# Offset start counts for the attention and expert-loop semaphores, and a separate semaphore for finished scatters

A Trainium2 kernel in raw Bass, reviewed for correctness before it was run.

## The reference

~~~python
import math
import jax, jax.numpy as jnp
from jax import lax
import numpy as np
D_MODEL = 1024
BATCH = 1
SEQ = 1024
DEPTH = 1
CHUNK = 64
POOL_WIDTH = D_MODEL // 2
POOL_WINDOWS = (2, 4, 8, 16)
N_POOL_GROUPS = len(POOL_WINDOWS)
POOL_GROUP = POOL_WIDTH // N_POOL_GROUPS
ATTN_WIDTH = D_MODEL - POOL_WIDTH
HEAD_DIM = 64
N_HEADS = ATTN_WIDTH // HEAD_DIM
Q_BLOCK = 128
IN_WIDTH = POOL_WIDTH + 3 * ATTN_WIDTH + N_HEADS
N_EXPERTS = 32
TOP_K = 4
D_EXPERT = D_MODEL
SWIGLU_LIMIT = 7.0
SWIGLU_ALPHA = 1.702
EXPERT_BLOCK = 128
RMS_EPS = 1e-5
kernel_name = 'hybrid_pool_fox_moe_block'
def rms_norm(x, g):
    xf = x.astype(jnp.float32)
    y = xf * lax.rsqrt(jnp.mean(xf * xf, axis=-1, keepdims=True) + RMS_EPS)
    return (y * g.astype(jnp.float32)).astype(x.dtype)
def pool_mixer(u, w_pool, pool_scale):
    B, S, _ = u.shape
    uf = u.astype(jnp.float32)
    cs = jnp.cumsum(uf, axis=1)
    t = jnp.arange(S)
    outs = []
    for gi, w in enumerate(POOL_WINDOWS):
        sl = slice(gi * POOL_GROUP, (gi + 1) * POOL_GROUP)
        c = cs[:, :, sl]
        lower = jnp.pad(c[:, :S - w], ((0, 0), (w, 0), (0, 0)))
        cnt = jnp.minimum(t + 1, w).astype(jnp.float32)
        outs.append((c - lower) / cnt[None, :, None] - uf[:, :, sl])
    p = jnp.stack(outs, axis=2).astype(u.dtype)
    y = jnp.einsum('bsgc,gcd->bsgd', p, w_pool).reshape(B, S, POOL_WIDTH)
    return y * pool_scale
def forgetting_attention(q, k, v, log_f):
    B, H, S, Dh = q.shape
    c = jnp.cumsum(log_f, axis=-1)
    kf = k.astype(jnp.float32)
    key_pos = jnp.arange(S)
    scale = HEAD_DIM ** -0.5
    def block(i):
        start = i * Q_BLOCK
        qb = lax.dynamic_slice_in_dim(q, start, Q_BLOCK, axis=2).astype(jnp.float32)
        cb = lax.dynamic_slice_in_dim(c, start, Q_BLOCK, axis=2)
        logits = jnp.einsum('bhqd,bhkd->bhqk', qb, kf) * scale + cb[..., :, None] - c[..., None, :]
        q_pos = start + jnp.arange(Q_BLOCK)
        mask = key_pos[None, :] <= q_pos[:, None]
        logits = jnp.where(mask, logits, -jnp.inf)
        p = jax.nn.softmax(logits, axis=-1)
        return jnp.einsum('bhqk,bhkd->bhqd', p.astype(v.dtype), v)
    out = lax.map(block, jnp.arange(S // Q_BLOCK))
    return jnp.moveaxis(out, 0, 2).reshape(B, H, S, Dh)
def clamped_swiglu(a):
    x_glu, x_lin = a[..., :D_EXPERT], a[..., D_EXPERT:]
    x_glu = jnp.minimum(x_glu, SWIGLU_LIMIT)
    x_lin = jnp.clip(x_lin, -SWIGLU_LIMIT, SWIGLU_LIMIT)
    return x_glu * jax.nn.sigmoid(SWIGLU_ALPHA * x_glu) * (x_lin + 1.0)
def moe_ffn(h, w_router, b_router, w_up, b_up, w_down, b_down):
    B, S, D = h.shape
    T = B * S
    hf = h.reshape(T, D)
    logits = (hf @ w_router).astype(jnp.float32) + b_router.astype(jnp.float32)
    top_vals, top_idx = lax.top_k(logits, TOP_K)
    gates = jax.nn.softmax(top_vals, axis=-1)
    n_assign = T * TOP_K
    flat_e = top_idx.reshape(-1).astype(jnp.int32)
    flat_tok = jnp.arange(n_assign, dtype=jnp.int32) // TOP_K
    order = jnp.argsort(flat_e)
    sorted_e = flat_e[order]
    sorted_tok = flat_tok[order]
    sorted_gate = gates.reshape(-1)[order]
    counts = jnp.bincount(flat_e, length=N_EXPERTS)
    starts = jnp.cumsum(counts) - counts
    padded = (counts + EXPERT_BLOCK - 1) // EXPERT_BLOCK * EXPERT_BLOCK
    pad_ends = jnp.cumsum(padded)
    pad_starts = pad_ends - padded
    dest = pad_starts[sorted_e] + (jnp.arange(n_assign, dtype=jnp.int32) - starts[sorted_e])
    n_rows = n_assign + N_EXPERTS * EXPERT_BLOCK
    n_blocks = n_rows // EXPERT_BLOCK
    row_tok = jnp.full((n_rows,), T, jnp.int32).at[dest].set(sorted_tok)
    row_gate = jnp.zeros((n_rows,), jnp.float32).at[dest].set(sorted_gate)
    block_e = jnp.minimum(
        jnp.searchsorted(pad_ends, jnp.arange(n_blocks) * EXPERT_BLOCK, side='right'),
        N_EXPERTS - 1)
    h_pad = jnp.concatenate([hf, jnp.zeros((1, D), hf.dtype)], axis=0)
    xs = h_pad[row_tok].reshape(n_blocks, EXPERT_BLOCK, D)
    def expert_block(args):
        xb, e = args
        a = xb @ w_up[e] + b_up[e]
        return clamped_swiglu(a) @ w_down[e] + b_down[e]
    ys = lax.map(expert_block, (xs, block_e)).reshape(n_rows, D)
    contrib = ys.astype(jnp.float32) * row_gate[:, None]
    out = jax.ops.segment_sum(contrib, row_tok, num_segments=T + 1)[:T]
    return out.reshape(B, S, D).astype(h.dtype)
def setup_inputs(seed: int = 0) -> dict:
    key = jax.random.key(seed)
    ks = jax.random.split(key, 16)
    f32 = jnp.float32
    L = DEPTH
    def nrm(k, shape, scale):
        return jax.random.normal(k, shape, f32) * scale
    return {
        'x': nrm(ks[0], (BATCH, SEQ, D_MODEL), 1.0),
        'g_mix': 1.0 + nrm(ks[1], (L, D_MODEL), 0.05),
        'w_in': nrm(ks[2], (L, D_MODEL, IN_WIDTH), D_MODEL ** -0.5),
        'b_forget': 2.0 + nrm(ks[3], (L, N_HEADS), 0.5),
        'w_pool': nrm(ks[4], (L, N_POOL_GROUPS, POOL_GROUP, POOL_GROUP), POOL_GROUP ** -0.5),
        'pool_scale': 1.0 + nrm(ks[5], (L, POOL_WIDTH), 0.1),
        'w_out': nrm(ks[6], (L, D_MODEL, D_MODEL), D_MODEL ** -0.5),
        'g_ffn': 1.0 + nrm(ks[7], (L, D_MODEL), 0.05),
        'w_router': nrm(ks[8], (L, D_MODEL, N_EXPERTS), D_MODEL ** -0.5),
        'b_router': nrm(ks[9], (L, N_EXPERTS), 0.01),
        'w_up': nrm(ks[10], (L, N_EXPERTS, D_MODEL, 2 * D_EXPERT), D_MODEL ** -0.5),
        'b_up': nrm(ks[11], (L, N_EXPERTS, 2 * D_EXPERT), 0.01),
        'w_down': nrm(ks[12], (L, N_EXPERTS, D_EXPERT, D_MODEL), D_EXPERT ** -0.5),
        'b_down': nrm(ks[13], (L, N_EXPERTS, D_MODEL), 0.01),
        'g_final': 1.0 + nrm(ks[14], (D_MODEL,), 0.05),
    }
def reference(x, g_mix, w_in, b_forget, w_pool, pool_scale, w_out, g_ffn,
              w_router, b_router, w_up, b_up, w_down, b_down, g_final):
    B, S, D = x.shape
    for l in range(DEPTH):
        h = rms_norm(x, g_mix[l])
        proj = h @ w_in[l]
        o = POOL_WIDTH
        u = proj[..., :o]
        q = proj[..., o:o + ATTN_WIDTH]
        k = proj[..., o + ATTN_WIDTH:o + 2 * ATTN_WIDTH]
        v = proj[..., o + 2 * ATTN_WIDTH:o + 3 * ATTN_WIDTH]
        f_logit = proj[..., o + 3 * ATTN_WIDTH:]
        to_heads = lambda t: t.reshape(B, S, N_HEADS, HEAD_DIM).transpose(0, 2, 1, 3)
        log_f = jax.nn.log_sigmoid(f_logit.astype(jnp.float32) + b_forget[l].astype(jnp.float32))
        log_f = log_f.transpose(0, 2, 1)
        y_pool = pool_mixer(u, w_pool[l], pool_scale[l])
        y_attn = forgetting_attention(to_heads(q), to_heads(k), to_heads(v), log_f)
        y_attn = y_attn.transpose(0, 2, 1, 3).reshape(B, S, ATTN_WIDTH)
        x = x + jnp.concatenate([y_pool, y_attn], axis=-1) @ w_out[l]
        h2 = rms_norm(x, g_ffn[l])
        x = x + moe_ffn(h2, w_router[l], b_router[l], w_up[l], b_up[l], w_down[l], b_down[l])
    return rms_norm(x, g_final)
_drawn_inputs = setup_inputs
def setup_inputs(seed=0):
    import zlib
    import numpy as np
    out = dict(_drawn_inputs(seed))
    spreads = {}
    factors = {'b_up': 8.0, 'b_down': 8.0}
    for name, (base, spread) in spreads.items():
        noise = np.random.default_rng([zlib.crc32(name.encode()), seed]).standard_normal(out[name].shape)
        drawn = base * np.exp(spread * noise) if base else spread * noise
        out[name] = __import__('jax').numpy.asarray(drawn.astype(out[name].dtype))
    for name, factor in factors.items():
        out[name] = (out[name] * factor).astype(out[name].dtype)
    return out
~~~

## The kernel before

This version passed the check below.

Parts that the change does not touch are left out, as marked.

~~~python
from contextlib import ExitStack
import numpy as np
import concourse.bass as bass
from concourse import mybir
F32 = mybir.dt.float32
F32R = mybir.dt.float32r
BF16 = mybir.dt.bfloat16
I32 = mybir.dt.int32
U32 = mybir.dt.uint32
ALU = mybir.AluOpType
ACT = mybir.ActivationFunctionType
AX = mybir.AxisListType
P = 128
D = 1024
S = 1024
KT = D // P
NT = S // P
PW = 512
NG = 4
PAD = 16
AW = 512
HD = 64
NH = AW // HD
NE = 32
TOPK = 4
EPS = 1e-5
LIMIT = 7.0
ALPHA = 1.702
NEG = -1.0e30
CW = 512
HW_ = 256
RAW = 3
RING = 4
PRO_PIECES = 12
SLOTS = 192
MAX_ITEMS = 53
ITEMS = 56
NCH = 6
NPC = 2 * NCH
WIDTHS = (128, 160, SLOTS)
ROW = D + NE
# ... lines 42 to 54 left out
def build(nc, x, g_mix, w_in, b_forget, w_pool, pool_scale, w_out, g_ffn, w_router, b_router,
          w_up, b_up, w_down, b_down, g_final, ident_in, out, phases=9, dbg=None):
    ctx = ExitStack()
    with ctx:
        def sem(name):
            return ctx.enter_context(nc.semaphore(name))
        x_rows = x.rearrange("b s d -> (b s) d")
        out_rows = out.rearrange("b s d -> (b s) d")
        qk_d = nc.dram_tensor("qk_d", [4, AW, S], F32).ap()
        v_d = nc.dram_tensor("v_d", [S, NH, 2, HD], F32).ap()
        negc_d = nc.dram_tensor("negc_d", [2, NH, S], F32).ap()
        yp_d = nc.dram_tensor("yp_d", [PW, S], F32).ap()
        h2g_d = nc.dram_tensor("h2g_d", [S, ROW], F32).ap()
        acc_d = nc.dram_tensor("acc_d", [S, D], F32).ap()
# ... lines 69 to 83 left out
        ps = ctx.enter_context(nc.psum_tensor("ps", [P, 8 * 512], F32))
# ... lines 85 to 139 left out
        NV, NQK, NU = 16, 16, 8
        GRP = NV + NQK + NU
        SPLIT_AT = {NT: 4, NV: 5, NV + 4: 6, NV + 8: 7}
# ... lines 143 to 168 left out
        with nc.Block() as block:
# ... lines 170 to 190 left out
            def _(pool):
# ... lines 192 to 195 left out
                for n in range(NV + NQK):
                    pool.wait_ge(s_gl, n + 1)
                    for part in range(2):
                        if n < NV:
                            pc, i = divmod(n, NT)
                            dst = v_d[i * P:(i + 1) * P, 4 * pc:4 * pc + 4, part, :]
                            src = stage[n % 2][part][:, 0:HW_].rearrange("p (h d) -> p h d", h=4)
                        else:
                            ft, half = divmod(n - NV, 2)
                            dst = qk_d[2 * (ft // 4) + part, (ft % 4) * P:(ft % 4 + 1) * P, half * 512:half * 512 + 512]
                            src = stage[n % 2][part][:]
                        pool.dma_start(dst, src.bitcast(F32)).then_inc(s_st[n % 2], 16)
                pool.wait_ge(s_st[0], 16 * (NV + NQK))
# ... lines 209 to 229 left out
            def forget_act(act):
# ... lines 231 to 240 left out
                act.wait_ge(s_fv, 5)
                for part, t in enumerate((nhi, nlo)):
                    act.dma_start(negc_d[part], t[:].bitcast(F32)).then_inc(s_nc, 16)
            POOL_DONE = []
            done = 3
# ... lines 246 to 468 left out
        QA = [m.take(f"qa{i}", [P, S], F32R) for i in range(2)]
        KA = [m.take(f"ka{i}", [P, S], F32R) for i in range(2)]
        QB = [m.take(f"qb{i}", [P, S], F32R) for i in range(2)]
        KB = [m.take(f"kb{i}", [P, S], F32R) for i in range(2)]
        VV = [m.take(f"vv{i}", [P, NT, P], F32R) for i in range(2)]
# ... lines 474 to 482 left out
        QT = 2 * NT
        NB = [1] * 4 + [2] * 4
        TB = 2 * sum(NB)
        first_bank = [sum(NB[:i]) for i in range(NT)]
        s_ld = [sem(f"head_landed{i}") for i in range(2)]
        s_on = sem("attn_consts")
# ... lines 489 to 492 left out
        s_Pn = sem("prob_normed")
        s_T = sem("prob_transposed")
        s_Th = sem("pt_hi_done")
        s_Tl = sem("pt_lo_done")
# ... lines 497 to 499 left out
        with nc.Block() as block:
# ... lines 501 to 514 left out
                load_head(1, 1)
                with sp.Fori(0, NH // 2 - 1) as j:
                    for s in range(2):
                        sp.wait_ge(s_O, 8 * j + 2 + 4 * (s + 1))
                        load_head(2 * j + 2 + s, s)
            @block.gpsimd
            def _(pool):
                pool.memset(onesf[:], 1.0).then_inc(s_on, 1)
                pool.memset(maskb[:], 0.0).then_inc(s_on, 1)
                pool.wait_ge(s_on, 2)
                pool.affine_select(out=maskb[:], in_=maskb[:], pattern=[[-1, P]], compare_op=ALU.is_ge,
                                   fill=NEG, base=0, channel_multiplier=1).then_inc(s_on, 1)
                with pool.Fori(0, NH // 2) as j:
                    for n in range(QT):
                        qi = n % NT
                        pool.wait_ge(s_rr, QT * j + n + 1)
                        w = (qi + 1) * P
                        pool.tensor_tensor(pr[n % 2][:, 0:w], pr[n % 2][:, 0:w], rrs[:, n:n + 1].to_broadcast([P, w]),
                                           ALU.mult).then_inc(s_Pn, 1)
            @block.scalar
            def _(act):
                act.sem_inc(s_P, 2)
                act.wait_ge(s_on, 3)
                for s in range(2):
                    act.activation(QB[s][HD:P], onesf[HD:P], ACT.Copy).then_inc(s_on, 1)
                with act.Fori(0, NH // 2) as j:
                    def exp(n):
                        w = (n % NT + 1) * P
                        act.wait_ge(s_nm, QT * j + n + 1)
                        act.wait_ge(s_T, TB * j + 2 + (first_bank[(n - 2) % NT] + NB[(n - 2) % NT]
                                                       + (TB // 2) * ((n - 2) // NT)))
                        src = psum2[n % 2][:, 0:w]
                        act.activation(pr[n % 2][:, 0:w], src, ACT.Exp, bias=nmx[:, n:n + 1],
                                       accum_out=rsm[:, n:n + 1]).then_inc(s_P, 1)
                    def pt_hi(n):
                        h2, qi = divmod(n, NT)
                        g = n // 2
                        for b in range(NB[qi]):
                            tb = (TB // 2) * h2 + first_bank[qi] + b
                            blocks = min(4, qi + 1 - 4 * b)
                            act.wait_ge(s_T, TB * j + 2 + tb + 1)
                            if b == 0 and n % 2 == 0:
                                act.wait_ge(s_O, 8 * j + g + 1)
                            act.activation(pth[g % 2][:, 4 * b:4 * b + blocks, (n % 2) * P:(n % 2 + 1) * P],
                                           psum[4 + tb % 2][:, 0:blocks * P].rearrange("p (k t) -> p k t", t=P),
                                           ACT.Copy).then_inc(s_Th, 1)
                    def o_tmp(g):
                        act.wait_ge(s_O, 8 * j + 2 + g + 1)
                        act.activation(otmp[g % 2][:], psum[6 + g % 2][HD:P, 0:2 * P], ACT.Copy).then_inc(s_Oa, 1)
                    exp(0)
                    for n in range(QT):
                        if n + 1 < QT:
                            exp(n + 1)
                        pt_hi(n)
                        if n % 2 == 0 and n >= 2:
                            o_tmp(n // 2 - 1)
                    o_tmp(QT // 2 - 1)
            @block.vector
            def _(dve):
                dve.sem_inc(s_Tl, 2)
                dve.sem_inc(s_Oy, 2)
                with dve.Fori(0, NH // 2) as j:
                    def neg_max(n):
                        w = (n % NT + 1) * P
                        dve.wait_ge(s_S, QT * j + n + 1)
                        dve.tensor_reduce(nmx[:, n:n + 1], psum2[n % 2][:, 0:w], AX.X, ALU.max,
                                          negate=True).then_inc(s_nm, 1)
                    def inv(n):
                        dve.wait_ge(s_P, QT * j + n + 3)
                        dve.reciprocal(rrs[:, n:n + 1], rsm[:, n:n + 1]).then_inc(s_rr, 1)
                    def pt_lo(n):
                        h2, qi = divmod(n, NT)
                        g = n // 2
                        for b in range(NB[qi]):
                            tb = (TB // 2) * h2 + first_bank[qi] + b
                            blocks = min(4, qi + 1 - 4 * b)
                            dve.wait_ge(s_Th, TB * j + tb + 1)
                            sl = (slice(None), slice(4 * b, 4 * b + blocks), slice((n % 2) * P, (n % 2 + 1) * P))
                            dve.tensor_tensor(ptl[g % 2][sl],
                                              psum[4 + tb % 2][:, 0:blocks * P].rearrange("p (k t) -> p k t", t=P),
                                              pth[g % 2][sl].bitcast(F32), ALU.subtract).then_inc(s_Tl, 1)
                    def y_out(g):
                        dve.wait_ge(s_Oa, 8 * j + g + 1)
                        hh_ = g // 4
                        dve.tensor_tensor(ya[HD * hh_:HD * hh_ + HD, bass.ds(j, 1), (g % 4) * 2 * P:(g % 4 + 1) * 2 * P],
                                          psum[6 + g % 2][0:HD, 0:2 * P].unsqueeze(1), otmp[g % 2][:].unsqueeze(1),
                                          ALU.add).then_inc(s_Oy, 1)
                    neg_max(0)
                    inv(0)
                    for n in range(QT):
                        if n + 1 < QT:
                            neg_max(n + 1)
                            inv(n + 1)
                        pt_lo(n)
                        if n % 2 == 0 and n >= 2:
                            y_out(n // 2 - 1)
                    y_out(QT // 2 - 1)
            @block.tensor
            def _(pe):
                pe.sem_inc(s_T, 2)
                pe.sem_inc(s_O, 2)
                pe.wait_ge(s_on, 5)
                with pe.Fori(0, NH // 2) as j:
                    def logits(n):
                        h2, qi = divmod(n, NT)
                        if qi == 0:
                            pe.wait_ge(s_ld[h2], 128 * j + 128)
                        pe.wait_ge(s_P, QT * j + n + 1)
                        q = slice(qi * P, (qi + 1) * P)
                        w = (qi + 1) * P
                        for c0 in range(0, w, 512):
                            c1 = min(c0 + 512, w)
                            o = psum2[n % 2][:, c0:c1]
                            diag = c1 == w
                            pe.matmul(o, QA[h2][:, q], KA[h2][:, c0:c1], start=True, stop=False)
                            last = pe.matmul(o, QB[h2][0:HD + 2, q], KB[h2][0:HD + 2, c0:c1], start=False, stop=not diag)
                            if diag:
                                last = pe.matmul(psum2[n % 2][:, w - P:w], identb[:], maskb[:], start=False, stop=True)
                        last.then_inc(s_S, 1)
                    def transposes(n):
                        h2, qi = divmod(n, NT)
                        pe.wait_ge(s_Pn, QT * j + n + 1)
                        for b in range(NB[qi]):
                            tb = (TB // 2) * h2 + first_bank[qi] + b
                            pe.wait_ge(s_Tl, TB * j + tb + 1)
                            for k in range(4 * b, min(4 * b + 4, qi + 1)):
                                last = pe.transpose(psum[4 + tb % 2][:, (k - 4 * b) * P:(k - 4 * b + 1) * P],
                                                    pr[n % 2][:, k * P:(k + 1) * P], ident[:])
                            last.then_inc(s_T, 1)
                    def product(g):
                        h2, gq = divmod(g, 4)
                        tb_end = (TB // 2) * h2 + first_bank[2 * gq + 1] + NB[2 * gq + 1]
                        pe.wait_ge(s_Tl, TB * j + 2 + tb_end)
                        pe.wait_ge(s_Oy, 8 * j + g + 1)
                        last_k = 2 * gq + 1
                        for k in range(last_k + 1):
                            c = P if k == last_k else 0
                            for part in (pth, ptl):
                                last = pe.matmul(psum[6 + g % 2][:, c:2 * P], VV[h2][:, k, :], part[g % 2][:, k, c:2 * P],
                                                 start=(k == 0 and part is pth), stop=(k == last_k and part is ptl))
                        last.then_inc(s_O, 1)
                    logits(0)
# ... lines 657 to 711 left out
        RV = 14
# ... lines 713 to 897 left out
        BIGI = 4096
# ... lines 899 to 1000 left out
        sel = m.take("select", [P, NT, 2 * P], BF16)
        pcol = m.take("position_col", [P, NT], F32)
        ixs = m.take("row_index_sum", [P, 2], F32)
        ixn = m.take("row_index_next", [P, 2], U32)
        ixc = m.take("row_index_now", [P, 2], U32)
        gn = m.take("gate_next", [P, 2], F32)
        gc = m.take("gate_now", [P, 2], F32)
        BLK = (P, SLOTS - P)
        s_z = sem("moe_zeroed")
        s_pc = sem("position_col_done")
        s_sel = sem("select_done")
        s_ip = sem("index_product")
        s_is = sem("index_sum_done")
        s_ix = sem("index_done")
        s_rw = sem("rows_landed")
        s_xt = sem("x_transposed")
        s_xh = sem("x_hi_done")
        s_xl = sem("x_lo_done")
        s_gn = sem("gate_next_done")
        s_cur = sem("index_gate_now")
        s_evd = sem("up_evacuated")
        s_eva = sem("down_evacuated")
        s_sg = sem("sigmoid_done")
        s_tm = sem("glu_lin_done")
        s_hf = sem("hidden_done")
        s_uh = sem("hidden_hi_done")
        s_ul = sem("hidden_lo_done")
        s_yt = sem("y_transposed")
        s_ye = sem("y_rows_done")
        s_sc = sem("scattered")
        GLU, LIN = (0, 2), (1, 3)
        with nc.Block() as block:
            def split_width(eng, n, f):
                with eng.If(n < WIDTHS[0] + 1):
                    f(WIDTHS[0])
                with eng.Else():
                    with eng.If(n < WIDTHS[1] + 1):
                        f(WIDTHS[1])
                    with eng.Else():
                        f(WIDTHS[2])
            @block.sync
            def _(sp):
                n_items = sp.value_load(nit[0:1, 0:1], min_val=NE, max_val=MAX_ITEMS)
                with sp.Fori(0, n_items) as i:
                    e = sp.value_load(tab[0:1, 0, bass.ds(i, 1)], min_val=0, max_val=NE - 1)
                    for c in range(RAW, NCH):
                        sp.wait_ge(s_lo, i * NPC + (PRO_PIECES + 2 * (c - RAW) + 2))
                        sp.dma_start(raw[c % RAW][:], item_chunk(e, c)).then_inc(s_raw[c % RAW], 16)
                    with sp.If(i + 1 < n_items):
                        e2 = sp.value_load(tab[0:1, 0, bass.ds(i + 1, 1)], min_val=0, max_val=NE - 1)
                        for c in range(RAW):
                            sp.wait_ge(s_lo, i * NPC + (PRO_PIECES + 2 * (c + RAW) + 2))
                            sp.dma_start(raw[c][:], item_chunk(e2, c)).then_inc(s_raw[c], 16)
            @block.gpsimd
            def _(pool):
                for b in range(2):
                    pool.memset(rows[b][:], 0.0).then_inc(s_z, 1)
                pool.memset(sel[:, :, SLOTS:], 0.0).then_inc(s_z, 1)
                pool.memset(yt[:], 0.0).then_inc(s_z, 1)
                n_items = pool.value_load(nit[0:1, 0:1], min_val=NE, max_val=MAX_ITEMS)
                rows_less_2, last_row = pool.alloc_register("rows_less_2"), pool.alloc_register("last_row")
                pool.reg_mov(rows_less_2, S - 2)
                def gather(i):
                    pool.wait_ge(s_ix, i + 1)
                    pool.reg_add(last_row, rows_less_2, 1)
                    for b in range(2):
                        pool.indirect_dma_start(out=rows[b][0:BLK[b], :], out_offset=None, in_=h2g_d,
                                                in_offset=bass.IndirectOffsetOnAxis(ap=ixn[0:BLK[b], b:b + 1], axis=0),
                                                bounds_check=last_row, oob_is_err=False).then_inc(s_rw, 16)
                pool.wait_ge(s_z, 5)
                gather(0)
                with pool.Fori(0, n_items) as i:
                    with pool.If(i + 1 < n_items):
                        gather(i + 1)
                    pool.wait_ge(s_ye, 4 * i + 4)
                    pool.wait_ge(s_sc, 32 * i)
                    pool.reg_add(last_row, rows_less_2, 1)
                    for b in range(2):
                        pool.indirect_dma_start(out=acc_d, out_offset=bass.IndirectOffsetOnAxis(ap=ixc[0:BLK[b], b:b + 1], axis=0),
                                                in_=yr[b][0:BLK[b], :], in_offset=None, bounds_check=last_row,
                                                oob_is_err=False, compute_op=ALU.add).then_inc(s_sc, 16)
                pool.wait_ge(s_sc, n_items * 32)
            @block.scalar
            def _(act):
                act.sem_inc(s_eva, 2)
                n_items = act.value_load(nit[0:1, 0:1], min_val=NE, max_val=MAX_ITEMS)
                def hi(i, q):
                    slot = (q // 2) % RAW
                    act.wait_ge(s_raw[slot], i * 32 + (32 + 16 * (q // 2 // RAW + 1)))
                    if q >= RING:
                        act.wait_ge(s_pd, i * NPC + (q - RING + 1))
                    act.activation(wh[q % RING][:], raw[slot][:, :, (q % 2) * HW_:(q % 2 + 1) * HW_],
                                   ACT.Copy).then_inc(s_hi, 1)
                def x_hi(i):
                    for r in range(4):
                        act.wait_ge(s_xt, 4 * i + r + 1)
                        act.activation(xh[:, 2 * r:2 * r + 2, :],
                                       psum[4 + r][:, 0:2 * SLOTS].rearrange("p (k t) -> p k t", k=2),
                                       ACT.Copy).then_inc(s_xh, 1)
                def body(i, w, has_next):
                    for c in range(4):
                        hi(i, RING + 2 * c)
                        hi(i, RING + 2 * c + 1)
                        if c in GLU:
                            act.wait_ge(s_evd, 4 * i + c + 1)
                            act.activation(sg[:, :, 0:w], gl[:, :, 0:w], ACT.Sigmoid, scale=ALPHA).then_inc(s_sg, 1)
                        else:
                            act.wait_ge(s_hf, 2 * i + c // 2 + 1)
                            act.activation(uh[:, 4 * (c // 2):4 * (c // 2) + 4, 0:w], hf[:, :, 0:w], ACT.Copy).then_inc(s_uh, 1)
                def tail(i, w, c, has_next):
                    act.wait_ge(s_pd, i * NPC + 2 * c + 2)
                    if c == 4:
                        act.wait_ge(s_yt, 4 * i)
                    for b in range(2):
                        last = act.activation(yt[:, 4 * (c - 4) + 2 * b:4 * (c - 4) + 2 * b + 2, 0:w],
                                              psum[2 * (c % 2) + b][:, 0:2 * w].rearrange("p (k t) -> p k t", k=2),
                                              ACT.Copy)
                    last.then_inc(s_eva, 1)
                def by_width(i, f):
                    n = act.value_load(tab[0:1, 1, bass.ds(i, 1)], min_val=0, max_val=S)
                    split_width(act, n, f)
                act.wait_ge(s_z, 5)
                for q in range(RING):
                    hi(0, q)
                x_hi(0)
                with act.Fori(0, n_items) as i:
                    by_width(i, lambda w: body(i, w, None))
                    with act.If(i + 1 < n_items):
                        x_hi(i + 1)
                        hi(i, NPC)
                        hi(i, NPC + 1)
                    by_width(i, lambda w: tail(i, w, 4, None))
                    with act.If(i + 1 < n_items):
                        hi(i, NPC + 2)
                        hi(i, NPC + 3)
                    by_width(i, lambda w: tail(i, w, 5, None))
                    for half in range(2):
                        for b in range(2):
                            act.wait_ge(s_yt, 4 * i + 2 * half + b + 1)
                            if half == 0 and b == 0:
                                act.wait_ge(s_sc, 32 * i)
                                act.wait_ge(s_cur, i + 1)
                            act.activation(yr[b][0:BLK[b], half * 512:(half + 1) * 512],
                                           psum[4 + 2 * half + b][0:BLK[b], :], ACT.Copy,
                                           scale=gc[0:BLK[b], b:b + 1]).then_inc(s_ye, 1)
            @block.vector
            def _(dve):
                n_items = dve.value_load(nit[0:1, 0:1], min_val=NE, max_val=MAX_ITEMS)
                dve.memset(gn[:], 0.0).then_inc(s_z, 1)
                def position_col(i):
                    e = dve.value_load(tab[0:1, 0, bass.ds(i, 1)], min_val=0, max_val=NE - 1)
                    dve.wait_ge(s_ip, i)
                    dve.tensor_scalar(pcol[:].unsqueeze(2), posm[:, :, bass.ds(e, 1)], tbf[:, bass.ds(i, 1)], None,
                                      ALU.subtract).then_inc(s_pc, 1)
                    dve.wait_ge(s_pc, i + 1)
                    for t in range(NT):
                        last = dve.tensor_scalar(sel[:, t, 0:SLOTS], ios[:], pcol[:, t:t + 1], None, ALU.is_equal)
                    last.then_inc(s_sel, 1)
                def index(i):
                    dve.wait_ge(s_ip, i + 1)
                    dve.tensor_scalar(ixs[:], psum[4][:, 0:4].rearrange("p (b a) -> p b a", a=2)[:, :, 0], float(BIGI), None,
                                      ALU.add).then_inc(s_is, 1)
                    dve.wait_ge(s_is, i + 1)
                    dve.tensor_tensor(ixn[:], ixs[:], psum[4][:, 0:4].rearrange("p (b a) -> p b a", a=2)[:, :, 1],
                                      ALU.add).then_inc(s_ix, 1)
                def lo(i, q):
                    slot = (q // 2) % RAW
                    dve.wait_ge(s_hi, i * NPC + (PRO_PIECES + q + 1))
                    dve.tensor_tensor(wl[q % RING][:], raw[slot][:, :, (q % 2) * HW_:(q % 2 + 1) * HW_],
                                      wh[q % RING][:].bitcast(F32), ALU.subtract).then_inc(s_lo, 1)
                def x_lo(i):
                    e = dve.value_load(tab[0:1, 0, bass.ds(i, 1)], min_val=0, max_val=NE - 1)
                    dve.wait_ge(s_rw, 32 * i + 32)
                    dve.wait_ge(s_cur, i)
                    for b in range(2):
                        dve.tensor_copy(gn[0:BLK[b], b:b + 1], rows[b][0:BLK[b], bass.ds(e + D, 1)]).then_inc(s_gn, 1)
                    for r in range(4):
                        dve.wait_ge(s_xh, 4 * i + r + 1)
                        dve.tensor_tensor(xl[:, 2 * r:2 * r + 2, :],
                                          psum[4 + r][:, 0:2 * SLOTS].rearrange("p (k t) -> p k t", k=2),
                                          xh[:, 2 * r:2 * r + 2, :].bitcast(F32), ALU.subtract).then_inc(s_xl, 1)
                def evac(i, w, c, e):
                    dve.wait_ge(s_pd, i * NPC + 2 * c + 2)
                    part = c // 2
                    if c in GLU:
                        dve.wait_ge(s_hf, 2 * i + part)
                        for t in range(4):
                            last = dve.tensor_scalar(gl[:, t, 0:w], psum[2 * (c % 2) + t // 2][:, (t % 2) * w:(t % 2 + 1) * w],
                                                     bup[:, 4 * part + t, bass.ds(e, 1)], LIMIT, ALU.add, ALU.min)
                        last.then_inc(s_evd, 1)
                        return
                    for t in range(4):
                        last = dve.tensor_scalar(ln_[:, t, 0:w], psum[2 * (c % 2) + t // 2][:, (t % 2) * w:(t % 2 + 1) * w],
                                                 bup[:, KT + 4 * part + t, bass.ds(e, 1)], LIMIT + 1.0, ALU.add, ALU.min)
                    last.then_inc(s_evd, 1)
                    dve.wait_ge(s_evd, 4 * i + c + 1)
                    dve.scalar_tensor_tensor(out=tm[:, :, 0:w], in0=ln_[:, :, 0:w], scalar=1.0 - LIMIT, in1=gl[:, :, 0:w],
                                             op0=ALU.max, op1=ALU.mult).then_inc(s_tm, 1)
                    dve.wait_ge(s_tm, 2 * i + part + 1)
                    dve.wait_ge(s_sg, 2 * i + part + 1)
                    dve.tensor_tensor(hf[:, :, 0:w], tm[:, :, 0:w], sg[:, :, 0:w], ALU.mult).then_inc(s_hf, 1)
                    dve.wait_ge(s_uh, 2 * i + part + 1)
                    dve.tensor_tensor(ul[:, 4 * part:4 * part + 4, 0:w], hf[:, :, 0:w],
                                      uh[:, 4 * part:4 * part + 4, 0:w].bitcast(F32), ALU.subtract).then_inc(s_ul, 1)
                def step(i, w, c, e):
                    lo(i, RING + 2 * c)
                    evac(i, w, c, e)
                    lo(i, RING + 2 * c + 1)
                dve.wait_ge(s_z, 5)
                position_col(0)
                index(0)
                for q in range(RING):
                    lo(0, q)
                x_lo(0)
                with dve.Fori(0, n_items) as i:
                    e = dve.value_load(tab[0:1, 0, bass.ds(i, 1)], min_val=0, max_val=NE - 1)
                    n = dve.value_load(tab[0:1, 1, bass.ds(i, 1)], min_val=0, max_val=S)
                    with dve.If(i + 1 < n_items):
                        position_col(i + 1)
                    split_width(dve, n, lambda w: step(i, w, 0, e))
                    dve.wait_ge(s_sc, 32 * i)
                    dve.wait_ge(s_ye, 4 * i)
                    dve.wait_ge(s_gn, 2 * i + 2)
                    dve.wait_ge(s_ix, i + 1)
                    dve.tensor_copy(ixc[:], ixn[:])
                    dve.tensor_copy(gc[:], gn[:]).then_inc(s_cur, 1)
                    with dve.If(i + 1 < n_items):
                        index(i + 1)
                    def rest(w):
                        for c in range(1, 4):
                            step(i, w, c, e)
                    split_width(dve, n, rest)
                    with dve.If(i + 1 < n_items):
                        x_lo(i + 1)
                        for q in range(NPC, NPC + RING):
                            lo(i, q)
            @block.tensor
            def _(pe):
                n_items = pe.value_load(nit[0:1, 0:1], min_val=NE, max_val=MAX_ITEMS)
                def index_product(i):
                    pe.wait_ge(s_sel, i + 1)
                    for b in range(2):
                        for t in range(NT):
                            last = pe.matmul(psum[4][:, 2 * b:2 * b + 2], sel[:, t, b * P:(b + 1) * P], tok2[:, t, :],
                                             start=(t == 0), stop=(t == NT - 1))
                    last.then_inc(s_ip, 1)
                def x_transposes(i):
                    pe.wait_ge(s_rw, 32 * i + 32)
                    pe.wait_ge(s_ix, i + 1)
                    for r in range(4):
                        for j in range(2):
                            k = 2 * r + j
                            pe.transpose(psum[4 + r][:, j * SLOTS:j * SLOTS + P], rows[0][:, k * P:(k + 1) * P], ident[:])
                            last = pe.transpose(psum[4 + r][:, j * SLOTS + P:(j + 1) * SLOTS],
                                                rows[1][0:BLK[1], k * P:(k + 1) * P], ident[0:BLK[1], 0:BLK[1]])
                        last.then_inc(s_xt, 1)
                def group(i, w, c):
                    sh, sl_ = (xh, xl) if c < 4 else (uh, ul)
                    if c == 0:
                        pe.wait_ge(s_eva, 2 * i + 1)
                        pe.wait_ge(s_xl, 4 * i + 4)
                    elif c == 1:
                        pe.wait_ge(s_eva, 2 * i + 2)
                    else:
                        pe.wait_ge(s_evd, 4 * i + c - 1)
                    for a in range(2):
                        q = 2 * c + a
                        pe.wait_ge(s_lo, i * NPC + (PRO_PIECES + q + 1))
                        for t in range(2):
                            o = psum[2 * (c % 2) + a][:, t * w:(t + 1) * w]
                            f = slice(t * P, (t + 1) * P)
                            for k in range(KT):
                                if c == 4 and a == 0 and t == 0 and k % 4 == 0:
                                    pe.wait_ge(s_ul, 2 * i + k // 4 + 1)
                                pe.matmul(o, wh[q % RING][:, k, f], sh[:, k, 0:w], start=(k == 0), stop=False)
                                pe.matmul(o, wh[q % RING][:, k, f], sl_[:, k, 0:w], start=False, stop=False)
                                last = pe.matmul(o, wl[q % RING][:, k, f], sh[:, k, 0:w], start=False, stop=(k == KT - 1))
                        last.then_inc(s_pd, 1)
                pe.wait_ge(s_z, 5)
                index_product(0)
                x_transposes(0)
                with pe.Fori(0, n_items) as i:
                    n = pe.value_load(tab[0:1, 1, bass.ds(i, 1)], min_val=0, max_val=S)
                    def up(cs):
                        def f(w):
                            for c in cs:
                                group(i, w, c)
                        return f
                    split_width(pe, n, up((0, 1)))
                    with pe.If(i + 1 < n_items):
                        pe.wait_ge(s_ye, 4 * i)
                        index_product(i + 1)
                    split_width(pe, n, up((2, 3)))
                    with pe.If(i + 1 < n_items):
                        x_transposes(i + 1)
                    split_width(pe, n, up((4, 5)))
                    with pe.If(i + 1 < n_items):
                        pe.wait_ge(s_xl, 4 * i + 8)
                    pe.wait_ge(s_ye, 4 * i)
                    pe.wait_ge(s_eva, 2 * i + 4)
                    for half in range(2):
                        for b in range(2):
                            for j in range(4):
                                k = 4 * half + j
                                last = pe.transpose(psum[4 + 2 * half + b][0:BLK[b], j * P:(j + 1) * P],
                                                    yt[:, k, b * P:b * P + BLK[b]], ident[:])
                            last.then_inc(s_yt, 1)
        m = phase("fin")
        ac = [m.take(f"acc{i}", [P, D], F32) for i in range(NT)]
        oo = [m.take(f"out{i}", [P, D], F32) for i in range(NT)]
        gfin = m.take("g_final_row", [P, D], F32)
        dump = m.take("final_dump", [P, D], BF16)
        fs = m.take("final_small", [P, 3 * NT], F32)
        s_fl = [sem(f"acc_landed{i}") for i in range(NT)]
        s_fa2 = sem("final_act")
        s_fr = sem("final_recip")
        s_fo = sem("final_rows")
        s_fs = sem("final_stored")
        s_gf = sem("g_final_landed")
        with nc.Block() as block:
            @block.sync
            def _(sp):
                for i in range(NT):
                    sp.dma_start(ac[i][:], acc_d[i * P:(i + 1) * P, :]).then_inc(s_fl[i], 16)
                    if i == 0:
                        sp.dma_start(gfin[:], g_final.unsqueeze(0).to_broadcast([P, D])).then_inc(s_gf, 16)
                for i in range(NT):
                    sp.wait_ge(s_fo, i + 1)
# ... lines 1329 to 1348 left out
_INS = ["x", "g_mix", "w_in", "b_forget", "w_pool", "pool_scale", "w_out", "g_ffn", "w_router", "b_router",
        "w_up", "b_up", "w_down", "b_down", "g_final"]
def kernel(**inputs):
# ... lines 1352 to 1355 left out
    for name in _INS + ["identity"]:
        a = np.eye(P, dtype=np.float32) if name == "identity" else np.ascontiguousarray(inputs[name])
        arrays[f"in_{name}"] = a
        args.append(nc.dram_tensor(f"in_{name}", a.shape, mybir.dt.from_np(a.dtype), kind="ExternalInput").ap())
    args.append(nc.dram_tensor("out_0", (1, S, D), F32, kind="ExternalOutput").ap())
# ... lines 1361 to 1364 left out
~~~

## The change

The change removes waits whose target is zero on the first trip of a loop. Several semaphores get a starting increment from the engine that owns them, and every wait on them is raised by the same amount. The scatter semaphore counts DMA completions, so it gets no starting increment. Instead the gpsimd queue waits for each pair of scatters to land and then raises a new semaphore, `s_sd`, on which the scalar and vector engines wait before they reuse the row and index buffers.

~~~diff
--- before.py
+++ after.py
@@ -540,9 +540,9 @@
                 with act.Fori(0, NH // 2) as j:
                     def exp(n):
                         w = (n % NT + 1) * P
                         act.wait_ge(s_nm, QT * j + n + 1)
-                        act.wait_ge(s_T, TB * j + 2 + (first_bank[(n - 2) % NT] + NB[(n - 2) % NT]
+                        act.wait_ge(s_T, TB * j + 3 + (first_bank[(n - 2) % NT] + NB[(n - 2) % NT]
                                                        + (TB // 2) * ((n - 2) // NT)))
                         src = psum2[n % 2][:, 0:w]
                         act.activation(pr[n % 2][:, 0:w], src, ACT.Exp, bias=nmx[:, n:n + 1],
                                        accum_out=rsm[:, n:n + 1]).then_inc(s_P, 1)
@@ -551,9 +551,9 @@
                         g = n // 2
                         for b in range(NB[qi]):
                             tb = (TB // 2) * h2 + first_bank[qi] + b
                             blocks = min(4, qi + 1 - 4 * b)
-                            act.wait_ge(s_T, TB * j + 2 + tb + 1)
+                            act.wait_ge(s_T, TB * j + 3 + tb + 1)
                             if b == 0 and n % 2 == 0:
                                 act.wait_ge(s_O, 8 * j + g + 1)
                             act.activation(pth[g % 2][:, 4 * b:4 * b + blocks, (n % 2) * P:(n % 2 + 1) * P],
                                            psum[4 + tb % 2][:, 0:blocks * P].rearrange("p (k t) -> p k t", t=P),
@@ -610,9 +610,9 @@
                             y_out(n // 2 - 1)
                     y_out(QT // 2 - 1)
             @block.tensor
             def _(pe):
-                pe.sem_inc(s_T, 2)
+                pe.sem_inc(s_T, 3)
                 pe.sem_inc(s_O, 2)
                 pe.wait_ge(s_on, 5)
                 with pe.Fori(0, NH // 2) as j:
                     def logits(n):
@@ -1026,9 +1026,10 @@
         s_uh = sem("hidden_hi_done")
         s_ul = sem("hidden_lo_done")
         s_yt = sem("y_transposed")
         s_ye = sem("y_rows_done")
-        s_sc = sem("scattered")
+        s_sc = sem("scatter_landed")
+        s_sd = sem("scatters_done")
         GLU, LIN = (0, 2), (1, 3)
         with nc.Block() as block:
             def split_width(eng, n, f):
                 with eng.If(n < WIDTHS[0] + 1):
@@ -1066,24 +1067,26 @@
                     for b in range(2):
                         pool.indirect_dma_start(out=rows[b][0:BLK[b], :], out_offset=None, in_=h2g_d,
                                                 in_offset=bass.IndirectOffsetOnAxis(ap=ixn[0:BLK[b], b:b + 1], axis=0),
                                                 bounds_check=last_row, oob_is_err=False).then_inc(s_rw, 16)
+                pool.sem_inc(s_sd, 1)
                 pool.wait_ge(s_z, 5)
                 gather(0)
                 with pool.Fori(0, n_items) as i:
                     with pool.If(i + 1 < n_items):
                         gather(i + 1)
-                    pool.wait_ge(s_ye, 4 * i + 4)
-                    pool.wait_ge(s_sc, 32 * i)
+                    pool.wait_ge(s_ye, 4 * i + 5)
                     pool.reg_add(last_row, rows_less_2, 1)
                     for b in range(2):
                         pool.indirect_dma_start(out=acc_d, out_offset=bass.IndirectOffsetOnAxis(ap=ixc[0:BLK[b], b:b + 1], axis=0),
                                                 in_=yr[b][0:BLK[b], :], in_offset=None, bounds_check=last_row,
                                                 oob_is_err=False, compute_op=ALU.add).then_inc(s_sc, 16)
-                pool.wait_ge(s_sc, n_items * 32)
+                    pool.wait_ge(s_sc, i * 32 + 32)
+                    pool.sem_inc(s_sd, 1)
             @block.scalar
             def _(act):
                 act.sem_inc(s_eva, 2)
+                act.sem_inc(s_ye, 1)
                 n_items = act.value_load(nit[0:1, 0:1], min_val=NE, max_val=MAX_ITEMS)
                 def hi(i, q):
                     slot = (q // 2) % RAW
                     act.wait_ge(s_raw[slot], i * 32 + (32 + 16 * (q // 2 // RAW + 1)))
@@ -1104,14 +1107,14 @@
                         if c in GLU:
                             act.wait_ge(s_evd, 4 * i + c + 1)
                             act.activation(sg[:, :, 0:w], gl[:, :, 0:w], ACT.Sigmoid, scale=ALPHA).then_inc(s_sg, 1)
                         else:
-                            act.wait_ge(s_hf, 2 * i + c // 2 + 1)
+                            act.wait_ge(s_hf, 2 * i + c // 2 + 2)
                             act.activation(uh[:, 4 * (c // 2):4 * (c // 2) + 4, 0:w], hf[:, :, 0:w], ACT.Copy).then_inc(s_uh, 1)
                 def tail(i, w, c, has_next):
                     act.wait_ge(s_pd, i * NPC + 2 * c + 2)
                     if c == 4:
-                        act.wait_ge(s_yt, 4 * i)
+                        act.wait_ge(s_yt, 4 * i + 1)
                     for b in range(2):
                         last = act.activation(yt[:, 4 * (c - 4) + 2 * b:4 * (c - 4) + 2 * b + 2, 0:w],
                                               psum[2 * (c % 2) + b][:, 0:2 * w].rearrange("p (k t) -> p k t", k=2),
                                               ACT.Copy)
@@ -1135,30 +1138,32 @@
                         hi(i, NPC + 3)
                     by_width(i, lambda w: tail(i, w, 5, None))
                     for half in range(2):
                         for b in range(2):
-                            act.wait_ge(s_yt, 4 * i + 2 * half + b + 1)
+                            act.wait_ge(s_yt, 4 * i + 2 * half + b + 2)
                             if half == 0 and b == 0:
-                                act.wait_ge(s_sc, 32 * i)
-                                act.wait_ge(s_cur, i + 1)
+                                act.wait_ge(s_sd, i + 1)
+                                act.wait_ge(s_cur, i + 2)
                             act.activation(yr[b][0:BLK[b], half * 512:(half + 1) * 512],
                                            psum[4 + 2 * half + b][0:BLK[b], :], ACT.Copy,
                                            scale=gc[0:BLK[b], b:b + 1]).then_inc(s_ye, 1)
             @block.vector
             def _(dve):
                 n_items = dve.value_load(nit[0:1, 0:1], min_val=NE, max_val=MAX_ITEMS)
+                dve.sem_inc(s_cur, 1)
+                dve.sem_inc(s_hf, 1)
                 dve.memset(gn[:], 0.0).then_inc(s_z, 1)
                 def position_col(i):
                     e = dve.value_load(tab[0:1, 0, bass.ds(i, 1)], min_val=0, max_val=NE - 1)
-                    dve.wait_ge(s_ip, i)
+                    dve.wait_ge(s_ip, i + 1)
                     dve.tensor_scalar(pcol[:].unsqueeze(2), posm[:, :, bass.ds(e, 1)], tbf[:, bass.ds(i, 1)], None,
                                       ALU.subtract).then_inc(s_pc, 1)
                     dve.wait_ge(s_pc, i + 1)
                     for t in range(NT):
                         last = dve.tensor_scalar(sel[:, t, 0:SLOTS], ios[:], pcol[:, t:t + 1], None, ALU.is_equal)
                     last.then_inc(s_sel, 1)
                 def index(i):
-                    dve.wait_ge(s_ip, i + 1)
+                    dve.wait_ge(s_ip, i + 2)
                     dve.tensor_scalar(ixs[:], psum[4][:, 0:4].rearrange("p (b a) -> p b a", a=2)[:, :, 0], float(BIGI), None,
                                       ALU.add).then_inc(s_is, 1)
                     dve.wait_ge(s_is, i + 1)
                     dve.tensor_tensor(ixn[:], ixs[:], psum[4][:, 0:4].rearrange("p (b a) -> p b a", a=2)[:, :, 1],
@@ -1170,9 +1175,9 @@
                                       wh[q % RING][:].bitcast(F32), ALU.subtract).then_inc(s_lo, 1)
                 def x_lo(i):
                     e = dve.value_load(tab[0:1, 0, bass.ds(i, 1)], min_val=0, max_val=NE - 1)
                     dve.wait_ge(s_rw, 32 * i + 32)
-                    dve.wait_ge(s_cur, i)
+                    dve.wait_ge(s_cur, i + 1)
                     for b in range(2):
                         dve.tensor_copy(gn[0:BLK[b], b:b + 1], rows[b][0:BLK[b], bass.ds(e + D, 1)]).then_inc(s_gn, 1)
                     for r in range(4):
                         dve.wait_ge(s_xh, 4 * i + r + 1)
@@ -1182,9 +1187,9 @@
                 def evac(i, w, c, e):
                     dve.wait_ge(s_pd, i * NPC + 2 * c + 2)
                     part = c // 2
                     if c in GLU:
-                        dve.wait_ge(s_hf, 2 * i + part)
+                        dve.wait_ge(s_hf, 2 * i + part + 1)
                         for t in range(4):
                             last = dve.tensor_scalar(gl[:, t, 0:w], psum[2 * (c % 2) + t // 2][:, (t % 2) * w:(t % 2 + 1) * w],
                                                      bup[:, 4 * part + t, bass.ds(e, 1)], LIMIT, ALU.add, ALU.min)
                         last.then_inc(s_evd, 1)
@@ -1217,10 +1222,10 @@
                     n = dve.value_load(tab[0:1, 1, bass.ds(i, 1)], min_val=0, max_val=S)
                     with dve.If(i + 1 < n_items):
                         position_col(i + 1)
                     split_width(dve, n, lambda w: step(i, w, 0, e))
-                    dve.wait_ge(s_sc, 32 * i)
-                    dve.wait_ge(s_ye, 4 * i)
+                    dve.wait_ge(s_sd, i + 1)
+                    dve.wait_ge(s_ye, 4 * i + 1)
                     dve.wait_ge(s_gn, 2 * i + 2)
                     dve.wait_ge(s_ix, i + 1)
                     dve.tensor_copy(ixc[:], ixn[:])
                     dve.tensor_copy(gc[:], gn[:]).then_inc(s_cur, 1)
@@ -1275,8 +1280,10 @@
                                 pe.matmul(o, wh[q % RING][:, k, f], sh[:, k, 0:w], start=(k == 0), stop=False)
                                 pe.matmul(o, wh[q % RING][:, k, f], sl_[:, k, 0:w], start=False, stop=False)
                                 last = pe.matmul(o, wl[q % RING][:, k, f], sh[:, k, 0:w], start=False, stop=(k == KT - 1))
                         last.then_inc(s_pd, 1)
+                pe.sem_inc(s_ip, 1)
+                pe.sem_inc(s_yt, 1)
                 pe.wait_ge(s_z, 5)
                 index_product(0)
                 x_transposes(0)
                 with pe.Fori(0, n_items) as i:
@@ -1287,17 +1294,17 @@
                                 group(i, w, c)
                         return f
                     split_width(pe, n, up((0, 1)))
                     with pe.If(i + 1 < n_items):
-                        pe.wait_ge(s_ye, 4 * i)
+                        pe.wait_ge(s_ye, 4 * i + 1)
                         index_product(i + 1)
                     split_width(pe, n, up((2, 3)))
                     with pe.If(i + 1 < n_items):
                         x_transposes(i + 1)
                     split_width(pe, n, up((4, 5)))
                     with pe.If(i + 1 < n_items):
                         pe.wait_ge(s_xl, 4 * i + 8)
-                    pe.wait_ge(s_ye, 4 * i)
+                    pe.wait_ge(s_ye, 4 * i + 1)
                     pe.wait_ge(s_eva, 2 * i + 4)
                     for half in range(2):
                         for b in range(2):
                             for j in range(4):
~~~

## The check

The check is the build for the chip, then a run in the instruction-level simulator with its race detector on. The run must end, and the outputs must be finite and agree with the reference within bounds. The ways it can end:

A. it passes
B. a data race: two accesses to the same memory (SBUF, PSUM or DRAM) that nothing orders, a PSUM bank conflict among them
C. a semaphore race: a wait that different increments can meet, or an increment or clear that is not ordered with a wait and can change what the wait sees
D. deadlock or hang: instructions wait on each other for ever, whether the build finds the cycle, the simulator stops, or the run times out
E. NaN or inf turns up in an output or on the way
F. wrong values: finite, but they differ from the reference by more than the check allows
G. a read of memory that was never written or still holds another tile's data, or an access out of bounds
H. the build refuses the kernel: no space, an operand or instruction that the hardware rules do not allow, or a check of the builder such as low-precision accumulation
I. the chip stops the program with an error

## The review, before the run

**Scatter hand-off (the place that deserves the least trust).** `s_sc` is now raised only by the two scatters of a trip, 32 per trip. Its only waiter is gpsimd: `pool.wait_ge(s_sc, i * 32 + 32)`. That target is the full sum of everything issued so far, so no partial mix of the two DMAs can meet it.

`pool.sem_inc(s_sd, 1)` follows the wait in the same queue. With the opening increment, `s_sd` is 1 + (scatter pairs landed).
- ACT's `act.wait_ge(s_sd, i + 1)` needs scatters 0..i-1, exactly the old `32 * i`. It guards `yr`.
- DVE's wait of the same value guards `ixc`.
- DMA completion, the pool wait, the pool increment and the ACT or DVE wait form an unbroken chain, so there is no data race.

Scatter i still follows scatter i-1, because the wait ends trip i-1. The dropped final wait is covered by the last trip's wait (n_items * 32) before the final block reads `acc_d`.

**Deadlock through the moved wait.** `gather(i+1)` now queues behind the landing of scatter i-1. It needs `s_ix >= i+2`, raised by DVE's `index(i+1)` after DVE itself has waited `s_sd >= i+1`, the same event. Scatter i-1 needs `s_ye >= 4(i-1)+5 = 4i+1`, the opening one plus ACT's first i trips of four. No cycle is left. The last trip skips the gather on every engine alike.

**Offsets, semaphore by semaphore.**
- `s_T`: the start goes from 2 to 3. TB = 24, and `exp(0)` computes 8 + 2 - 12 = -2, so its target is 24j + 1. `exp(1)` gives 24j + 3, and `exp(2)` gives 24j + 4, the first bank. `pt_hi` moves by one too. At j = 1, `exp(0)` needs 25 = 3 + 22, which is the transposes through n = 14, the last user of `pr[0]`. Correct.
- `s_ye`: +1 from ACT. Pool `4 * i + 5`, DVE `4 * i + 1` and both PE waits `4 * i + 1` all moved.
- `s_hf`: +1 from DVE. ACT waits `2 * i + c // 2 + 2` and the GLU evacuation waits `2 * i + part + 1`. The subtract that writes `ul` relies on `s_uh`, which has no offset.
- `s_cur`: +1 from DVE. ACT waits i + 2 and `x_lo` waits i + 1. `x_lo(0)` passes on DVE's own opening increment.
- `s_ip`: +1 from PE. `position_col(i)` waits i + 1 and `index(i)` waits i + 2.
- `s_yt`: +1 from PE. `tail` waits 4i + 1 and the row evacuation waits `4 * i + 2 * half + b + 2`.

No visible wait on these names keeps its old value.

**Start-up.** First-trip waits now need another engine's opening increment. PE raises `s_ip` and `s_yt` before `pe.wait_ge(s_z, 5)`, and ACT raises `s_ye` before its first wait. DVE raises `s_cur` and `s_hf` before its memset, and pool raises `s_sd` before its `s_z` wait. None can be blocked by a waiter. `s_z` still totals five.

**Semaphore races.** Each offset comes from the engine that makes all later increments of that semaphore, and it precedes them in program order. The passing version already does this with `s_eva`, `s_O`, `s_Tl` and `s_P`. `s_sd` has one producer queue.

**Buffers and PSUM.**
- `rows`: `gather(i+1)` follows `s_ix`, hence `index_product(i+1)`, which PE runs after `x_transposes(i)`. It also follows DVE's gate copies.
- `ixn`: rewritten only after `x_lo` saw gather i land.
- Banks 4 to 7: the same events as before guard them, with shifted counts.
- Shapes, dtypes and arithmetic are unchanged, so numerics stay as they were.

**What stays open.** One more semaphore is allocated. The Trainium skill's overview gives 256 per core, and the omitted phases hide the full count, but the visible ones are far from that limit. A hidden wait on `s_T` in the omitted lines is improbable.

Chances: A 92, B 1.5, C 2, D 2, E 0.3, F 0.7, G 0.3, H 1, I 0.2.

Forecast: A.

## The result

The version passed the check.

## Which parts matter

Each of these was run through the same check:

- the change without its part at lines 1082 to 1113 (from `pool.wait_ge(s_sc, n_items * 32)`) of the kernel before: read memory that it had not written, or went out of bounds ("RuntimeError: Attempt to read data for sbuf tensor hidden_5066 (id: 144) accessed memory that's potentially conflicting with /   - x2_1_3271 (line 54, ")
- the change without its part at lines 1139 to 1152 (from `act.wait_ge(s_yt, 4 * i + 2 * half + b + 1)`) of the kernel before: deadlocked ("DeadlockException: Deadlock detected! / simulate(): machine quiescent with 6 timeline(s) still parked — deadlock: /   core 0 I-5216: parked on SemWait { wait: SyncWait { sync_type: semaphore, id: 178, ant_name: Some("index_done"), wait_mode: sem_ge_reg, wait_value: None, wait_reg: Some("Pool_tmp_5213") }, receive_overhead_ns: 8 }")
- the change without its part at lines 1221 to 1299 (from `dve.wait_ge(s_sc, 32 * i)`) of the kernel before: deadlocked ("DeadlockException: Deadlock detected! / simulate(): machine quiescent with 41 timeline(s) still parked — deadlock: /   core 0 I-5201: parked on SemWait { wait: SyncWait { sync_type: semaphore, id: 178, ant_name: Some("index_done"), wait_mode: sem_ge_imm, wait_value: Some(1), wait_reg: None }, receive_overhead_ns: 8 }")

## Why

**What the change does.** In the kernel before, first-trip waits on seven semaphores had the target zero: one wait each on `s_T`, `s_yt`, `s_hf`, `s_cur` and `s_ip`, and three each on `s_sc` and `s_ye`. Six of these semaphores now start higher by one, and every visible wait on them rises by one. `s_sc` counts DMA completions, so `s_sd` takes over its hand-off to the other engines. Apart from the gpsimd queue, which now waits for each pair of scatters before its next gather, the relation between waits and work is unchanged, and that is why the version holds. A slip leaves an increment without its matching wait, or a wait without its increment.

**`s_hf`, a wait that lagged.** DVE raises it once at the start. ACT's wait before it copies `hf` is `act.wait_ge(s_hf, 2 * i + c // 2 + 2)`, which is 2 at i = 0, c = 1: the opening one plus DVE's first product.

The run without lines 1082 to 1113 put back the old target, 1, while DVE's opening increment stayed. ACT could then read `hf` before any write, and the tool refused a read of "hidden_5066" over another tile's bytes. That this name is `hf` is inferred, since its allocation is not shown.

The same run also lacked `act.sem_inc(s_ye, 1)`, so by count DVE parks at `dve.wait_ge(s_ye, 4 * i + 1)` before it ever computes `hf`.

**`s_cur`, an opening increment left out.** In code order, DVE's `x_lo(0)` comes before the loop, and the copy into `gc` that raises `s_cur` comes inside it. `dve.wait_ge(s_cur, i + 1)` at i = 0 therefore needs `dve.sem_inc(s_cur, 1)`.

The run without lines 1139 to 1152 lacked that increment. DVE waits on its own later instruction and `index(1)` never runs. The report's Pool wait on "index_done" with a register target fits the `s_ix` wait in the loop's gather.

**`s_ip`, the same slip across two engines.** In `position_col(0)`, DVE waits on `s_ip` first and raises `s_sel` last. In `index_product(0)`, PE waits on `s_sel` first and raises `s_ip` last. `pe.sem_inc(s_ip, 1)` lets the DVE wait of 1 pass.

The run without lines 1221 to 1299 lacked it. DVE waits for PE and PE for DVE, so `index(0)` never runs. The reported wait on "index_done" for the value 1 fits `gather(0)`.

**Scatter hand-off.** `pool.wait_ge(s_sc, i * 32 + 32)` asks for the full count of every scatter issued so far. `pool.sem_inc(s_sd, 1)` follows it in the same queue. `s_sd >= i + 1` thus means that i pairs have landed, which protects `yr` from ACT and `ixc` from DVE. Raising `s_sd` before that wait could free both buffers while a scatter still reads them (not run). The last trip's wait replaces `n_items * 32`.

**`s_T`.** TB is 24. `exp(0)` has the bank term 8 + 2 - 12 = -2, so its target goes from 24j to 24j + 1, and the start goes from 2 to 3. `pt_hi` moves by one as well. Without its shift, it could copy a bank before the transpose that fills it (not run).

**What is not settled.** Each reduced run drops several edits at once, so the failures are tied to single lines by counting. No run isolates the `s_T` edits, the in-loop scatter wait or the `s_yt` offset.

## On a chip

A simulator pass does not show the chip's own timing of DMA completions. The Trainium skill's DMA page says that only a semaphore's full count means the data has landed, and the code waits for the full 32 per trip. The skill's PSUM page warns that an increment made by the sequencer alone does not prove that earlier engine work has finished; here `pool.sem_inc(s_sd, 1)` stands behind a wait on the DMA's own count, and the opening increments announce no work, but no chip run is shown.

## The review in hindsight

The forecast was right. Two steps decided it. The first was the table of offsets, which paired each opening increment with every visible wait and ended with "No visible wait on these names keeps its old value." The second was the start-up check, "First-trip waits now need another engine's opening increment", which placed each of the expert loop's opening increments before any wait that could block it.

The reduced runs fail where those steps looked: an ACT wait on `s_hf` that lags its opening increment, and missing opening increments on `s_cur` and `s_ip`. The review also saw that `x_lo(0)` passes on DVE's own opening increment, and without that increment DVE waits on itself.

It gave least trust to the scatter hand-off. No run tests that place alone, so the ranking is neither confirmed nor refuted. No wrong step was found.

## What to carry to other kernels

When a semaphore gets a starting increment, list every wait on it on every engine and check that all moved by the same amount. A wait left behind can pass early, here as a read of a buffer before its first write; a raised wait without its opening increment can deadlock, as it did here. Check the prologue calls first, because their waits may depend on an increment that the same queue makes only later. For a DMA semaphore, wait for the full count of everything issued before another semaphore announces the landing.
